# A change to a kernel

A Trainium2 kernel in raw Bass. Each change is traced through the code before it is run; then its result is given, and at the end why.

## The inputs

From the reference program:

~~~python
D_MODEL = 2048
BATCH = 1
SEQ = 256
DEPTH = 2
N_MIXERS = 4
DEEPNORM_ALPHA = (2.0 * DEPTH) ** 0.25
DEEPNORM_BETA = (8.0 * DEPTH) ** -0.25
LN_EPS = 1e-5
D_FF = 4 * D_MODEL
NEG_INF = -1e30
LRU_WIDTH = D_MODEL
LRU_BLOCKS = 8
LRU_BLOCK_W = LRU_WIDTH // LRU_BLOCKS
CONV_WIDTH = 4
LRU_C = 8.0
ATTN_HEAD_DIM = 128
ATTN_HEADS = D_MODEL // ATTN_HEAD_DIM
MOBA_BLOCK = 256
MOBA_TOPK = 3
MOBA_Q_CHUNK = 16
ROPE_THETA = 500000.0
ROPE_DIM = ATTN_HEAD_DIM // 4
RWKV_HEAD_DIM = 64
RWKV_HEADS = D_MODEL // RWKV_HEAD_DIM
RWKV_DECAY_LORA = 96
RWKV_AAA_LORA = 96
RWKV_GATE_LORA = 256
RWKV_LNX_EPS = 64e-5
POOL_WINDOWS = (2, 4, 8, 16)
POOL_GROUPS = len(POOL_WINDOWS)
POOL_GROUP_W = D_MODEL // POOL_GROUPS
kernel_name = "hybrid_rglru_moba_rwkv7_pool_deepnorm"
~~~

The reference program's inputs, by name, type and shape:

~~~text
x: float32 [1, 256, 2048]
ln_g: float32 [2, 2, 2048]
ln_b: float32 [2, 2, 2048]
mlp_w1: float32 [2, 2048, 8192]
mlp_w2: float32 [2, 8192, 2048]
rg_w_in: float32 [1, 2048, 4096]
rg_conv_w: float32 [1, 4, 2048]
rg_conv_b: float32 [1, 2048]
rg_gate_a_w: float32 [1, 8, 256, 256]
rg_gate_a_b: float32 [1, 8, 256]
rg_gate_x_w: float32 [1, 8, 256, 256]
rg_gate_x_b: float32 [1, 8, 256]
rg_lambda: float32 [1, 2048]
rg_w_out: float32 [1, 2048, 2048]
moba_w_qkv: float32 [1, 2048, 6144]
moba_w_out: float32 [1, 2048, 2048]
rwkv_mu: float32 [0, 6, 2048]
rwkv_w_rkv: float32 [0, 3, 2048, 2048]
rwkv_w0: float32 [0, 2048]
rwkv_w_w1: float32 [0, 2048, 96]
rwkv_w_w2: float32 [0, 96, 2048]
rwkv_a0: float32 [0, 2048]
rwkv_a_w1: float32 [0, 2048, 96]
rwkv_a_w2: float32 [0, 96, 2048]
rwkv_g_w1: float32 [0, 2048, 256]
rwkv_g_w2: float32 [0, 256, 2048]
rwkv_k_k: float32 [0, 2048]
rwkv_k_a: float32 [0, 2048]
rwkv_r_k: float32 [0, 32, 64]
rwkv_lnx_g: float32 [0, 2048]
rwkv_lnx_b: float32 [0, 2048]
rwkv_w_out: float32 [0, 2048, 2048]
pool_w: float32 [0, 4, 512, 512]
pool_scale: float32 [0, 2048]
~~~

## The kernel

This version passes the check below. Parts that the changes do not touch are left out, as marked.

~~~python
from contextlib import ExitStack
import numpy as np
import concourse.bass as bass
from concourse import mybir
F32 = mybir.dt.float32
F32R = mybir.dt.float32r
ALU = mybir.AluOpType
ACT = mybir.ActivationFunctionType
AX_X = mybir.AxisListType.X
P = 128
T = 256
D = 2048
NC = D // P
HALVES = T // P
GROUP = 4
NG = NC // GROUP
COLS = GROUP * P
KCH = 2
BLOCKS = NC // KCH
BLK = KCH * COLS
SPLITS = 4
AHEAD = 4
# ... lines 23 to 26 left out
CONV = 4
# ... lines 28 to 36 left out
B_G = B_GATES + BLOCKS
B_RO = B_G + NG * BLOCKS
B_MLP0 = B_RO + NG * BLOCKS
B_QKV = B_MLP0 + 2 * SLABS * NG * BLOCKS
B_MO = B_QKV + 3 * NG * BLOCKS
B_MLP1 = B_MO + NG * BLOCKS
B_END = B_MLP1 + 2 * SLABS * NG * BLOCKS
SLAB_BLOCKS = 2 * NG * BLOCKS
T_U, T_G, T_RO, T_MLP0, T_MO, T_MLP1 = 0, 4, 8, 12, 44, 48
R_X, R_CONV, R_RO, R_LN0, R_SQ0, R_LN1, R_ATT, R_LN2, R_SQ1 = 0, 8, 16, 24, 32, 64, 72, 80, 88
# ... lines 47 to 52 stand in the diff
                rope, out):
    with ExitStack() as ctx:
        def sb(name, shape, dt=F32):
            return ctx.enter_context(nc.sbuf_tensor(name, shape, dt))
        def sem(name):
            return ctx.enter_context(nc.semaphore(name))
        xin = sb("xin", [P, NC, 2, T], F32R)
        hid = sb("hid", [P, NC, 2, T], F32R)
        acc = sb("acc", [P, NC, T])
        f1 = sb("f1", [P, NC * T])
        f2 = sb("f2", [P, NC * T])
        f3 = sb("f3", [P, NC * T])
        e1 = sb("e1", [P, GROUP, T])
        e2 = sb("e2", [P, GROUP, T])
        wst = sb("wst", [P, BLOCKS, BLK])
        wh = sb("wh", [P, SPLITS, BLK], F32R)
        wl = sb("wl", [P, SPLITS, BLK], F32R)
        prm = sb("prm", [P, 256])
        ident = sb("ident", [P, P])
        eps = sb("eps", [P, 1])
        ones = sb("ones", [P, P])
        maskt = sb("maskt", [P, 3 * P])
        ropet = sb("ropet", [32, 2, T])
        small = sb("small", [P, 8, NC])
        stat = sb("stat", [P, 4, 8])
        ps = ctx.enter_context(nc.psum_tensor("ps", [P, 8, 512], F32))
        u3 = f1[:, :].rearrange("p (c t) -> p c t", t=T)
        r3 = f2[:, :].rearrange("p (c t) -> p c t", t=T)
        i3 = f3[:, :].rearrange("p (c t) -> p c t", t=T)
        qg = f1[:, 0:1024].rearrange("p (c t) -> p c t", t=T)
        kg = f1[:, 1024:2048].rearrange("p (c t) -> p c t", t=T)
        vg = f1[:, 2048:3072].rearrange("p (a n) -> p a n", a=HALVES)
        rot = f1[:, 3072:4096].rearrange("p (c t) -> p c t", t=T)
# ... lines 86 to 93 stand in the diff
        prm_loaded = sem("prm_loaded")
        wh_done = sem("wh_done")
        wl_done = sem("wl_done")
        mm_done = sem("mm_done")
        pair_ready = sem("pair_ready")
        psum_free = sem("psum_free")
        xt_done = sem("xt_done")
        xt_hi = sem("xt_hi")
# ... lines 102 to 121 left out
        prod_done = sem("prod_done")
        prod_hi = sem("prod_hi")
        acc_half = sem("acc_half")
        pool_sum = sem("pool_sum")
        acc_ready = sem("acc_ready")
        sq_hl = sem("sq_hl")
        sq_val = sem("sq_val")
        sq_hi = sem("sq_hi")
# ... lines 130 to 149 stand in the diff
        scores_done = sem("scores_done")
        att_link = sem("att_link")
        bias_ready = sem("bias_ready")
        exp_done = sem("exp_done")
        p_ready = sem("p_ready")
        v_stored = sem("v_stored")
        pt_done = sem("pt_done")
        pt_copied = sem("pt_copied")
        pv_done = sem("pv_done")
        pv_hi = sem("pv_hi")
        out_t = sem("out_t")
        out_copied = sem("out_copied")
# ... lines 162 to 169 stand in the diff
            return w.rearrange("(b k p) n -> b p k n", k=KCH, p=P)[:, :, :, bass.ds(first, COLS)]
        block = ctx.enter_context(nc.Block())
        @block.sync
        def _(sp):
            def load_block(src, kb, b):
                if b is not None:
                    sp.wait_ge(wl_done, b - (BLOCKS - 1))
                sp.dma_start(wst[:, kb, :].rearrange("p (k n) -> p k n", k=KCH), src)\
                  .then_inc(stage_full[kb], 16)
            def load_turn(w, col, b):
                col = sp.snap(col)
                src = cols_of(w, col)
                for kb in range(BLOCKS):
                    load_block(src[kb], kb, b + kb)
            w_in = rg_w_in[0]
            first = cols_of(w_in, D)
            x_tok = f1[:, :].rearrange("p (a n) -> p a n", a=HALVES)
            for kb in range(BLOCKS):
                if kb < NG:
                    sp.dma_start(x_tok[:, :, kb * COLS:(kb + 1) * COLS],
                                 x[0].rearrange("(a p) n -> p a n", p=P)[:, :, kb * COLS:(kb + 1) * COLS])\
                      .then_inc(x_loaded[kb], 16)
                load_block(first[kb], kb, None)
            with sp.Fori(1, NG) as t:
                load_turn(w_in, D + t * COLS, B_U + t * BLOCKS)
            for gb in range(BLOCKS):
                w = (rg_gate_a_w, rg_gate_x_w)[(gb // 2) % 2]
                n0 = (gb // 4) * 4 + (gb % 2) * 2
                sp.wait_ge(wl_done, B_GATES + gb - (BLOCKS - 1))
# ... lines 199 to 201 left out
            with sp.Fori(0, NG) as t:
                load_turn(w_in, t * COLS, B_G + t * BLOCKS)
            with sp.Fori(0, NG) as t:
                load_turn(rg_w_out[0], t * COLS, B_RO + t * BLOCKS)
            def load_mlp(layer, b0):
                with sp.Fori(0, SLABS) as s:
# ... lines 208 to 211 left out
                    with sp.Fori(0, NG) as t:
                        b = b0 + NG * BLOCKS + s * SLAB_BLOCKS + t * BLOCKS
                        slab = sp.snap(s + 0)
                        col = sp.snap(t * COLS)
                        for kb in range(BLOCKS):
                            src = w2[bass.ds(slab, 1), kb * KCH * P:(kb + 1) * KCH * P,
# ... lines 218 to 228 left out
            for g in range(NG):
                sp.wait_ge(out_copied, g + 1)
                sp.dma_start(out[0].rearrange("(a p) n -> p a n", p=P)[:, :, g * COLS:(g + 1) * COLS],
                             o3[:, :, g * COLS:(g + 1) * COLS]).then_inc(stored, 16)
            sp.wait_ge(stored, 16 * NG)
        @block.gpsimd
        def _(pool):
            pool.memset(ident[:, :], 0.0).then_inc(consts, 1)
            pool.memset(ones[:, :], 1.0 / D).then_inc(consts, 1)
            pool.memset(maskt[:, :], 0.0).then_inc(consts, 1)
            pool.wait_ge(consts, 3)
            pool.affine_select(out=ident[:, :], in_=ident[:, :], compare_op=ALU.not_equal, fill=1.0,
                               base=0, pattern=[[-1, P]], channel_multiplier=1).then_inc(consts, 1)
            for lo, base, n in ((0, 0, P), (P, P, 2 * P)):
                pool.affine_select(out=maskt[:, lo:lo + n], in_=maskt[:, lo:lo + n],
# ... lines 244 to 246 left out
            for g in range(NG):
                rows = slice(g * GROUP, (g + 1) * GROUP)
                if g >= 1:
                    pool.wait_ge(ui_ready, g)
                pool.tensor_tensor(e1[:, :, :], hid[:, rows, 0, :], hid[:, rows, 1, :], ALU.add)\
                    .then_inc(ui_sum, 1)
                pool.wait_ge(ui_sum, g + 1)
                pool.tensor_tensor(i3[:, rows, :], i3[:, rows, :], e1[:, :, :], ALU.mult)\
                    .then_inc(ui_ready, 1)
            for g in range(NG):
                rows = slice(g * GROUP, (g + 1) * GROUP)
                pool.wait_ge(rec_link, g + 1)
                pool.wait_ge(ui_ready, g + 1)
                pool.tensor_tensor(i3[:, rows, :], i3[:, rows, :], r3[:, rows, :], ALU.mult)\
                    .then_inc(b_ready, 1)
            def residual(use, ready):
                for g in range(NG):
                    rows = slice(g * GROUP, (g + 1) * GROUP)
                    pool.wait_ge(pair_ready, ready + 2 * g + 2)
                    pool.tensor_tensor(acc[:, rows, :], xin[:, rows, 0, :], xin[:, rows, 1, :],
                                       ALU.add).then_inc(pool_sum, 1)
# ... lines 268 to 300 stand in the diff
                    turn(src, j, b + j * BLOCKS, ready)
            def input_group(g):
                pe.wait_ge(x_loaded[g], 16)
                if g >= 2:
                    pe.wait_ge(pair_ready, 2 * (g - 1))
                for k in range(GROUP):
                    for h in range(HALVES):
                        c = g * GROUP + k
                        mm = pe.transpose(xt_bank(g)[:, k, h * P:(h + 1) * P],
                                          f1[:, h * D + c * P:h * D + (c + 1) * P], ident[:, :])
                mm.then_inc(xt_done, 1)
            def parameters():
                pe.wait_ge(prm_loaded, 16 * 8)
                pe.wait_ge(pair_ready, R_X + 6)
                for k in range(2):
                    mm = pe.transpose(ps[:, 4, k * P:(k + 1) * P], f2[:, k * P:(k + 1) * P], ident[:, :])
                mm.then_inc(prm_t, 1)
# ... lines 318 to 320 left out
            turn(xin, 0, B_U, R_X, {2: lambda: input_group(2), 4: lambda: input_group(3), 6: parameters})
            pe.wait_ge(prm_ready, 1)
            turn(xin, 1, B_U + BLOCKS, R_X)
            pair(xin, B_U + 2 * BLOCKS, R_X, T_U + 2)
            for gt in range(4):
                dst = banks(gt % 2)
                if gt < 2:
                    pe.wait_ge(psum_free, T_G + gt - 1)
                else:
                    pe.wait_ge(sig_done, gt - 1)
                pe.wait_ge(pair_ready, R_CONV + 4 * (gt // 2) + 4)
                for half in range(2):
                    gb = 2 * gt + half
                    pe.wait_ge(wl_done, B_GATES + gb + 1)
                    s = gb % SPLITS
                    for nl in range(2):
                        n = (gt // 2) * 4 + half * 2 + nl
                        for vc in range(2):
                            o = half * 4 + nl * 2 + vc
                            o_ap = dst[:, o // 2, (o % 2) * T:(o % 2 + 1) * T]
                            for kk in range(2):
                                w = slice((nl * 2 + kk) * LRU_W + vc * P, (nl * 2 + kk) * LRU_W + (vc + 1) * P)
                                c = 2 * n + kk
                                pe.matmul(o_ap, wh[:, s, w], hid[:, c, 0, :], start=(kk == 0), stop=False)
                                pe.matmul(o_ap, wh[:, s, w], hid[:, c, 1, :], start=False, stop=False)
                                mm = pe.matmul(o_ap, wl[:, s, w], hid[:, c, 0, :], start=False,
                                               stop=(kk == 1))
                    mm.then_inc(mm_done, 1)
            pe.wait_ge(sig_done, 3)
            with pe.Fori(0, NG // 2) as h:
                for j in range(2):
                    if j == 1:
                        pe.wait_ge(sig_done, 4)
                    pe.wait_ge(psum_free, h * 2 + (T_G + j - 1))
                    turn(xin, j, B_G + h * (2 * BLOCKS) + j * BLOCKS, R_X)
            def last_pair(src, b, ready, free, n):
                def shift():
# ... lines 358 to 376 stand in the diff
            def mlp(b0, ready_x, ready_h, free, n):
                def w1(s, slabs_blocks, slabs_turns):
                    with pe.Fori(0, NG // 2) as h:
                        pair(xin, b0 + slabs_blocks + h * (2 * BLOCKS), ready_x, free + slabs_turns + h * 2)
                with pe.Fori(0, SLABS - 1) as s:
                    w1(s, s * SLAB_BLOCKS, s * (2 * NG))
                    with pe.Fori(0, NG // 2) as h:
                        pair(hid, b0 + NG * BLOCKS + s * SLAB_BLOCKS + h * (2 * BLOCKS),
                             ready_h + s * (2 * NG), free + NG + s * (2 * NG) + h * 2)
# ... lines 386 to 388 left out
                free_out = free + NG + s * 2 * NG
                pair(hid, out, ready_h + s * (2 * NG), free_out)
                last_pair(hid, out + 2 * BLOCKS, ready_h + s * (2 * NG), free_out + 2, n)
            out_unit(B_RO, R_RO, T_RO, 0)
            mlp(B_MLP0, R_LN0, R_SQ0, T_MLP0, 1)
            with pe.Fori(0, NG // 2) as it:
                for j in range(2):
                    g = it * 2 + j
                    X, Y = banks(j), banks(1 - j)
                    b = B_QKV + it * (6 * BLOCKS) + j * (3 * BLOCKS)
                    turn(xin, j, b, R_LN1)
                    pe.wait_ge(pair_ready, it * 4 + (2 * j + R_ATT))
                    turn(xin, 1 - j, b + BLOCKS, R_LN1)
                    pe.wait_ge(qk_ready, it * 4 + 2 * j + 1)
                    for kb in range(BLOCKS):
                        if kb == BLOCKS // 2:
                            pe.wait_ge(qk_ready, it * 4 + 2 * j + 2)
                            for h in range(GROUP):
                                pe.matmul(Y[:, h, 0:P], qg[:, h, 0:P], kg[:, h, 0:P], start=True, stop=True)
                                mm = pe.matmul(Y[:, h, P:3 * P], qg[:, h, P:T], kg[:, h, :],
                                               start=True, stop=True)
                            mm.then_inc(scores_done, 1)
                        pe.wait_ge(wl_done, b + 2 * BLOCKS + kb + 1)
                        s = kb % SPLITS
                        for kk in range(KCH):
                            c = kb * KCH + kk
                            w = slice(kk * COLS, (kk + 1) * COLS)
                            for a in range(HALVES):
                                tok = slice(a * P, (a + 1) * P)
                                pe.matmul(X[:, a, :], xin[:, c, 0, tok], wh[:, s, w], start=(c == 0), stop=False)
                                pe.matmul(X[:, a, :], xin[:, c, 1, tok], wh[:, s, w], start=False, stop=False)
                                mm = pe.matmul(X[:, a, :], xin[:, c, 0, tok], wl[:, s, w], start=False,
                                               stop=(c == NC - 1))
                        mm.then_inc(mm_done, 1)
                    pe.wait_ge(p_ready, g + 1)
                    for h in range(GROUP):
                        for k in range(3):
                            mm = pe.transpose(Y[:, h, k * P:(k + 1) * P], prob[:, h, k * P:(k + 1) * P],
                                              ident[:, :])
                        mm.then_inc(pt_done, 1)
                    pe.wait_ge(v_stored, g + 1)
                    for h in range(GROUP):
                        pe.wait_ge(pt_copied, it * (2 * GROUP) + j * GROUP + h + 1)
                        o_ap = X[:, 2 + h // 2, (h % 2) * T:(h % 2 + 1) * T]
                        pe.matmul(o_ap, vg[:, 0, h * P:(h + 1) * P], probt[:, h, 0:2 * P],
                                  start=True, stop=False)
                        mm = pe.matmul(o_ap[:, P:T], vg[:, 1, h * P:(h + 1) * P], probt[:, h, 2 * P:3 * P],
                                       start=False, stop=True)
                    mm.then_inc(pv_done, 1)
            out_unit(B_MO, R_ATT, T_MO, 2)
# ... lines 439 to 452 stand in the diff
            for dst, n, src in ((f2[0:64, 0:P], 64, ln_g), (f2[64:128, 0:P], 64, ln_b)):
                act.dma_start(dst, src.rearrange("a b (c p) -> (a b c) p", p=P)).then_inc(prm_loaded, 16)
            act.dma_start(f2[0:64, P:2 * P], rg_conv_w.rearrange("l k (c p) -> (l k c) p", p=P))\
               .then_inc(prm_loaded, 16)
            act.dma_start(f2[64:80, P:2 * P], rg_conv_b.rearrange("l (c p) -> (l c) p", p=P))\
               .then_inc(prm_loaded, 16)
            act.dma_start(f2[80:96, P:2 * P], rg_gate_a_b.rearrange("l n (c p) -> (l n c) p", p=P))\
# ... lines 460 to 465 left out
            def split_hi(b, turn_no, off):
                kb = off % BLOCKS
                act.wait_ge(stage_full[kb], turn_no * 16 + 16 * (off // BLOCKS + 1))
                if not (isinstance(b, int) and b + off < SPLITS):
                    act.wait_ge(mm_done, b + (off - (SPLITS - 1)))
                act.activation(wh[:, off % SPLITS, :], wst[:, kb, :], ACT.Copy).then_inc(wh_done, 1)
            def splits(b, turn_no, lo=AHEAD, hi=AHEAD + BLOCKS):
                for off in range(lo, hi):
                    split_hi(b, turn_no, off)
            def take_hl(half, b, dst, done):
                act.wait_ge(mm_done, b + BLOCKS)
                act.activation(dst, banks(half)[:, :, T:2 * T], ACT.Copy).then_inc(done, 1)
            act.wait_ge(consts, 3)
            act.activation(eps[:, :], ones[:, 0:1], ACT.Copy, scale=LN_EPS * D).then_inc(eps_ready, 1)
            for g in range(NG):
                act.wait_ge(xt_done, g + 1)
                act.activation(xin[:, g * GROUP:(g + 1) * GROUP, 0, :], xt_bank(g), ACT.Copy).then_inc(xt_hi, 1)
                splits(0, 0, *FIRST[g])
            def conv_hi_part(g):
                act.wait_ge(conv_link, (g + 1) * CONV)
                act.activation(hid[:, g * GROUP:(g + 1) * GROUP, 0, :], e1[:, :, :], ACT.Copy)\
                   .then_inc(conv_hi, 1)
            for t in range(NG):
                b = B_U + t * BLOCKS
                splits(b, t, AHEAD, AHEAD + CONV)
                if t == 1:
                    act.wait_ge(sp_abs, 1)
                    act.activation(small[:, 1, :], small[:, 0, :], ACT.Exp, scale=-1.0).then_inc(sp_exp, 1)
# ... lines 494 to 498 left out
            for gt in range(4):
                splits(B_GATES, B_GATES // BLOCKS, AHEAD + 2 * gt, AHEAD + 2 * gt + 2)
                act.wait_ge(mm_done, B_GATES + 2 * gt + 2)
                dst, bias = ((r3, C_BA), (i3, C_BX))[gt % 2]
# ... lines 503 to 521 left out
            def gelu(g):
                act.wait_ge(psum_free, T_G + g + 1)
                act.activation(acc[:, g * GROUP:(g + 1) * GROUP, :], acc[:, g * GROUP:(g + 1) * GROUP, :],
                               ACT.Gelu_apprx_tanh).then_inc(gelu_done, 1)
            def product_hi(g):
                act.wait_ge(prod_done, g + 1)
                act.activation(hid[:, g * GROUP:(g + 1) * GROUP, 0, :], acc[:, g * GROUP:(g + 1) * GROUP, :],
                               ACT.Copy).then_inc(prod_hi, 1)
# ... lines 530 to 532 left out
            for t in range(NG):
                b, no = B_G + t * BLOCKS, B_G // BLOCKS + t
                off = AHEAD
                for k, (what, g) in enumerate(work[t]):
                    if t < 2 or k % 2 == 0:
                        splits(b, no, off, off + 2)
                        off += 2
                    what(g)
                splits(b, no, off, LATE)
                take_hl(t % 2, b, acc[:, t * GROUP:(t + 1) * GROUP, :], hl_copied)
                splits(b, no, LATE)
            gelu(NG - 1)
            product_hi(NG - 1)
            def last_pair(b, no, free, n, end=False):
                def square(g):
                    act.activation(squares[:, g * GROUP:(g + 1) * GROUP, :],
                                   acc[:, g * GROUP:(g + 1) * GROUP, :], ACT.Square).then_inc(ln_squared, 1)
                splits(b, no, AHEAD, BLOCKS)
                for g in range(2):
                    act.wait_ge(ln_centred, 2 * n + g + 1)
                    square(g)
                splits(b, no, BLOCKS)
                b, no = b + BLOCKS, no + 1
# ... lines 556 to 591 stand in the diff
            def copy_out(g):
                act.wait_ge(out_t, 2 * g + 2)
                act.activation(f2[:, :].rearrange("p (a n) -> p a n", a=HALVES)[:, :, g * COLS:(g + 1) * COLS],
                               banks(0)[:, 2 * (g % 2):2 * (g % 2) + 2, :], ACT.Copy).then_inc(out_copied, 1)
            def out_unit(b0, free, n):
                for j in range(2):
                    splits(b0 + j * BLOCKS, b0 // BLOCKS + j)
                last_pair(b0 + 2 * BLOCKS, b0 // BLOCKS + 2, free + 2, n)
            def mlp(b0, sq, free, n, end=False):
                def w1_turns(s, h):
                    for j in range(2):
                        b = b0 + s * SLAB_BLOCKS + h * (2 * BLOCKS) + j * BLOCKS
                        m = sq + s * NG + h * 2 + j
                        no = b0 // BLOCKS + s * (2 * NG) + h * 2 + j
                        splits(b, no, AHEAD, LATE)
                        take_hl(j, b, e1[:, :, :], sq_hl)
                        splits(b, no, LATE)
                        act.wait_ge(sq_val, m + 1)
                        rows = bass.ds(h * (2 * GROUP) + j * GROUP, GROUP)
                        act.activation(hid[:, rows, 0, :], e2[:, :, :], ACT.Copy).then_inc(sq_hi, 1)
# ... lines 612 to 625 left out
                last_pair(out, out // BLOCKS, free + s * 2 * NG + NG + 2, n, end)
            out_unit(B_RO, T_RO, 0)
            mlp(B_MLP0, 0, T_MLP0, 1)
            with act.Fori(0, NG // 2) as it:
                for j in range(2):
                    g = it * 2 + j
                    b = B_QKV + it * (6 * BLOCKS) + j * (3 * BLOCKS)
                    no = B_QKV // BLOCKS + it * 6 + j * 3
# ... lines 634 to 640 left out
                    for h in range(GROUP):
                        for a, cols in enumerate((slice(0, P), slice(P, 3 * P))):
                            ex = act.activation(prob[:, h, cols], prob[:, h, cols], ACT.Exp, scale=QK_SCALE,
                                                bias=stat[:, h, 2 + a:3 + a], accum_out=stat[:, h, 4 + a:5 + a])
                    ex.then_inc(exp_done, 1)
                    splits(bv, nv, AHEAD + 4, LATE)
                    act.wait_ge(mm_done, bv + BLOCKS)
                    act.activation(vg, banks(j)[:, 0:2, :], ACT.Copy).then_inc(v_stored, 1)
# ... lines 649 to 653 left out
                    act.activation(hid[:, bass.ds(g * GROUP, GROUP), 0, :],
                                   banks(j)[:, 2:4, :].rearrange("p b (c t) -> p (b c) t", t=T),
                                   ACT.Copy).then_inc(pv_hi, 1)
# ... lines 657 to 660 left out
        def _(dve):
            def split_lo(b, off):
                dve.wait_ge(wh_done, b + (off + 1))
                if not (isinstance(b, int) and b + off < SPLITS):
                    dve.wait_ge(mm_done, b + (off - (SPLITS - 1)))
                dve.tensor_tensor(wl[:, off % SPLITS, :], wst[:, off % BLOCKS, :], wh[:, off % SPLITS, :],
                                  ALU.subtract).then_inc(wl_done, 1)
            def splits(b, lo=AHEAD, hi=AHEAD + BLOCKS):
                for off in range(lo, hi):
                    split_lo(b, off)
# ... lines 671 to 673 left out
            for g in range(NG):
                dve.wait_ge(xt_hi, g + 1)
                dve.tensor_tensor(xin[:, g * GROUP:(g + 1) * GROUP, 1, :], xt_bank(g),
                                  xin[:, g * GROUP:(g + 1) * GROUP, 0, :], ALU.subtract)\
                   .then_inc(pair_ready, 2)
                splits(0, *FIRST[g])
            links = [0]
            def link(ins):
                links[0] += 1
                ins.then_inc(sp_link, 1)
# ... lines 684 to 686 left out
            def softplus_abs():
                dve.wait_ge(prm_t, 1)
                dve.tensor_copy(prm[:, :], ps[:, 4, 0:256]).then_inc(prm_ready, 1)
# ... lines 690 to 699 left out
            def softplus_series():
# ... lines 701 to 707 left out
                dve.tensor_scalar(pos4, p, LRU_C / 2, None, ALU.mult).then_inc(sp_ready, 1)
            def conv_step(g, k):
                if k == 0:
                    dve.wait_ge(psum_free, T_U + g + 1)
                    if g >= 1:
                        dve.wait_ge(pair_ready, R_CONV + 2 * g)
                for q in range(GROUP):
                    c = g * GROUP + q
                    col = C_CONVW + (CONV - 1 - k) * NC + c
                    if k == 0:
                        ins = dve.tensor_scalar(e1[:, q, :], u3[:, c, :], prm[:, col:col + 1],
                                                prm[:, C_CONVB + c:C_CONVB + c + 1], ALU.mult, ALU.add)
                    else:
                        ins = dve.scalar_tensor_tensor(out=e1[:, q, k:T], in0=u3[:, c, 0:T - k],
                                                       scalar=prm[:, col:col + 1], in1=e1[:, q, k:T],
                                                       op0=ALU.mult, op1=ALU.add)
                ins.then_inc(conv_link, 1)
            def conv_lo(g):
                rows = slice(g * GROUP, (g + 1) * GROUP)
                dve.wait_ge(conv_hi, g + 1)
                dve.tensor_tensor(hid[:, rows, 1, :], e1[:, :, :], hid[:, rows, 0, :], ALU.subtract)\
                   .then_inc(pair_ready, 2)
            for t in range(NG):
# ... lines 731 to 742 left out
                add_hh(t % 2, u3[:, t * GROUP:(t + 1) * GROUP, :], hl_copied, t + 1).then_inc(psum_free, 1)
# ... lines 744 to 752 left out
            def root(g):
                rows = slice(g * GROUP, (g + 1) * GROUP)
                dve.wait_ge(rec_root, g + 1)
                dve.scalar_tensor_tensor(out=r3[:, rows, :], in0=u3[:, rows, :], scalar=1.0,
                                         in1=r3[:, rows, :], op0=ALU.add, op1=ALU.mult).then_inc(rec_link, 1)
            def states(g):
                dve.wait_ge(b_ready, g + 1)
                for c in range(g * GROUP, (g + 1) * GROUP):
                    ins = dve.tensor_tensor_scan(out=r3[:, c, :], data0=u3[:, c, :], data1=i3[:, c, :],
                                                 initial=0.0, op0=ALU.mult, op1=ALU.add)
                ins.then_inc(h_ready, 1)
            def product(g):
                rows = slice(g * GROUP, (g + 1) * GROUP)
# ... lines 766 to 769 left out
            def product_lo(g):
                rows = slice(g * GROUP, (g + 1) * GROUP)
                dve.wait_ge(prod_hi, g + 1)
                dve.tensor_tensor(hid[:, rows, 1, :], acc[:, rows, :], hid[:, rows, 0, :], ALU.subtract)\
                   .then_inc(pair_ready, 2)
# ... lines 775 to 777 left out
            for t in range(NG):
# ... lines 779 to 792 left out
                add_hh(t % 2, acc[:, t * GROUP:(t + 1) * GROUP, :], hl_copied, T_G + t + 1)\
                    .then_inc(psum_free, 1)
# ... lines 795 to 797 left out
            def add_turn(half, b, rows, n):
                dve.wait_ge(mm_done, b + BLOCKS)
                dve.tensor_tensor(acc[:, rows, :], acc[:, rows, :], banks(half)[:, :, 0:T], ALU.add)\
                   .then_inc(acc_half, 1)
                dve.wait_ge(acc_half, n + 1)
                dve.tensor_tensor(acc[:, rows, :], acc[:, rows, :], banks(half)[:, :, T:2 * T], ALU.add)\
                   .then_inc(psum_free, 1)
            def last_pair(b, use, n0, free, n, end=False):
                rows = [slice(g * GROUP, (g + 1) * GROUP) for g in range(NG)]
                dve.wait_ge(psum_free, free)
                dve.wait_ge(acc_ready, NG * use + NG)
                dve.tensor_reduce(ln_sum, acc[:, 0:2 * GROUP, :].rearrange("p c t -> p t c"), AX_X, ALU.add)\
                   .then_inc(ln_part, 1)
                splits(b, AHEAD, AHEAD + 3)
                dve.wait_ge(ln_mm, 3 * n + 1)
                dve.tensor_scalar(ln_shift, ps[:, 4, 0:T], float(NC) / (2 * GROUP), None, ALU.mult)\
                   .then_inc(ln_shifted, 1)
                dve.wait_ge(ln_shifted, n + 1)
                for g in range(NG):
                    if g == 2:
                        splits(b, AHEAD + 3, AHEAD + 4)
                    dve.tensor_tensor(acc[:, rows[g], :], acc[:, rows[g], :],
                                      ln_shift.unsqueeze(1).to_broadcast([P, GROUP, T]), ALU.subtract)\
                       .then_inc(ln_centred if g < 2 else ln_late, 1)
                splits(b, AHEAD + 4, LATE)
                dve.wait_ge(ln_late, 2 * n + 2)
                add_turn(0, b, rows[2], n0)
                splits(b, LATE)
                b += BLOCKS
                dve.wait_ge(psum_free, free + 1)
                dve.tensor_reduce(ln_sum, acc[:, 0:3 * GROUP, :].rearrange("p c t -> p t c"), AX_X, ALU.add)\
                   .then_inc(ln_sums, 1)
                splits(b, AHEAD, AHEAD + 3)
# ... lines 831 to 893 stand in the diff
                for t in range(2):
                    b = b0 + t * BLOCKS
                    splits(b, AHEAD, LATE)
                    dve.wait_ge(acc_ready, NG * use + t + 1)
                    add_turn(t, b, slice(t * GROUP, (t + 1) * GROUP), n0 + t)
                    splits(b, LATE)
                last_pair(b0 + 2 * BLOCKS, use, n0 + 2, free + 2, n)
            def mlp(b0, sq, use, n0, free, n, end=False):
                def w1_turns(s, h):
                    for j in range(2):
                        b = b0 + s * SLAB_BLOCKS + h * (2 * BLOCKS) + j * BLOCKS
                        m = sq + s * NG + h * 2 + j
                        rows = bass.ds(h * (2 * GROUP) + j * GROUP, GROUP)
                        splits(b, AHEAD, LATE)
                        add_hh(j, e1[:, :, :], sq_hl, m + 1).then_inc(psum_free, 1)
                        dve.wait_ge(psum_free, free + s * (2 * NG) + h * 2 + (j + 1))
                        dve.scalar_tensor_tensor(out=e2[:, :, :], in0=e1[:, :, :], scalar=0.0, in1=e1[:, :, :],
                                                 op0=ALU.max, op1=ALU.mult).then_inc(sq_val, 1)
                        splits(b, LATE)
                        dve.wait_ge(sq_hi, m + 1)
                        dve.tensor_tensor(hid[:, rows, 1, :], e2[:, :, :], hid[:, rows, 0, :], ALU.subtract)\
                           .then_inc(pair_ready, 2)
                def w2_turns(s, h):
                    for j in range(2):
                        b = b0 + NG * BLOCKS + s * SLAB_BLOCKS + h * (2 * BLOCKS) + j * BLOCKS
                        splits(b, AHEAD, LATE)
# ... lines 920 to 922 left out
                        splits(b, LATE)
# ... lines 924 to 940 left out
            with dve.Fori(0, NG // 2) as it:
                for j in range(2):
                    g = it * 2 + j
                    b = B_QKV + it * (6 * BLOCKS) + j * (3 * BLOCKS)
                    for part, dst in enumerate((qg, kg)):
# ... lines 946 to 948 left out
                        add_hh((j, 1 - j)[part], dst, hl_copied, T_RO + n + 1).then_inc(qk_link, 1)
                        dve.wait_ge(qk_link, links + 1)
                        dve.tensor_tensor(cosd[0:32, :, :], dst[0:32, :, :], cos_t, ALU.mult)
                        dve.stream_shuffle(rot[0:32, :, :], dst[0:32, :, :], swap).then_inc(qk_link, 1)
# ... lines 953 to 984 left out
                    rows = bass.ds(g * GROUP, GROUP)
                    dve.tensor_tensor(hid[:, rows, 1, :],
                                      banks(j)[:, 2:4, :].rearrange("p b (c t) -> p (b c) t", t=T),
                                      hid[:, rows, 0, :], ALU.subtract).then_inc(pair_ready, 2)
# ... lines 989 to 1014 left out
~~~

## The check

Each version is built for the chip and then run in the instruction-level simulator with its race detector on. The run must end, and the outputs must be finite and agree with the reference within bounds. A version can fail by a data race, a semaphore race, a deadlock, NaN or inf, wrong values, a read of memory that it has not written, or a refusal by the build. The simulator fills memory that was never written with NaN and refuses most reads of bytes that still belong to an earlier tile. The race detector takes semaphore waits and drains, with what follows from them, as order. Queue order serves between TensorE's matmuls and transposes, except in the row-tile case below; on another engine it does not order a compute instruction's write after an earlier compute instruction's read, whatever the distance. It also counts as data races, when nothing orders them, two engines on one PSUM bank and 32-partition quadrant, reads included; two matmuls from different row tiles of one tiling mode into one bank and quadrant; and two Pool instructions in which different Q7 cores both read or both write the same 16 partitions, the cores being counted from each operand's start partition. A wait on an engine's compute instruction covers its earlier compute instructions. Most reads of SBUF or PSUM bytes last written under another tensor's name are refused, padding included.

## Change 1, to the kernel above

~~~diff
--- before.py
+++ after.py
@@ -47,6 +47,8 @@
 LATE = AHEAD + BLOCKS - 1
 FIRST = ((0, 1), (1, 2), (2, 4), (4, 4))
 STEPS = NC // 2
+DVE_STEPS = 4
+PIECES = ((0, 2), (2, 3), (3, 4))
 C_LNG, C_LNB, C_CONVW, C_CONVB, C_BA, C_BX, C_LAM = 0, 64, 128, 192, 208, 224, 240
 def build_trunk(nc, x, ln_g, ln_b, mlp_w1, mlp_w2, rg_w_in, rg_conv_w, rg_conv_b, rg_gate_a_w,
                 rg_gate_a_b, rg_gate_x_w, rg_gate_x_b, rg_lambda, rg_w_out, moba_w_qkv, moba_w_out,
@@ -86,8 +88,8 @@
         cosd = f2[:, 3072:4096].rearrange("p (c t) -> p c t", t=T)
         prob = f2[:, 0:1536].rearrange("p (h n) -> p h n", n=3 * P)
         probt = f2[:, 1536:3072].rearrange("p (h n) -> p h n", n=3 * P)
-        (ln_shift, ln_sum, ln_sumsq, ln_sum3, ln_sumsq3, ln_sqm, ln_var_t, ln_std, ln_rstd) = \
-            (f3[:, k * T:(k + 1) * T] for k in range(9))
+        (ln_shift, ln_sum, ln_sumsq, ln_pair, ln_pairsq, ln_mean, ln_sqm, ln_var_t, ln_std, ln_rstd) = \
+            (f3[:, k * T:(k + 1) * T] for k in range(10))
         squares = f1[:, :].rearrange("p (c t) -> p c t", t=T)
         stage_full = [sem(f"stage_full{s}") for s in range(BLOCKS)]
         x_loaded = [sem(f"x_loaded{g}") for g in range(NG)]
@@ -130,20 +132,22 @@
         ln_part = sem("ln_part")
         ln_mm = sem("ln_mm")
         ln_shifted = sem("ln_shifted")
+        ln_centred = sem("ln_centred")
         ln_late = sem("ln_late")
-        ln_zero = sem("ln_zero")
-        ln_centred = sem("ln_centred")
         ln_squared = sem("ln_squared")
         ln_sums = sem("ln_sums")
+        piece_mm = sem("piece_mm")
+        piece_half = sem("piece_half")
+        piece_added = sem("piece_added")
+        ln_pairs = sem("ln_pairs")
         ln_sqmean = sem("ln_sqmean")
-        ln_inv = sem("ln_inv")
+        ln_copied = sem("ln_copied")
         ln_var = sem("ln_var")
         ln_root = sem("ln_root")
+        ln_inv = sem("ln_inv")
+        ln_zero = sem("ln_zero")
+        ln_zero_p = sem("ln_zero_p")
         ln_scaled = sem("ln_scaled")
-        ln_value = sem("ln_value")
-        ln_first = sem("ln_first")
-        half_added = sem("half_added")
-        half_done = sem("half_done")
         ln_hi = sem("ln_hi")
         qk_link = sem("qk_link")
         qk_ready = sem("qk_ready")
@@ -162,8 +166,6 @@
         stored = sem("stored")
         def banks(half):
             return ps[:, 4 * half:4 * half + 4, :]
-        def step_of(k):
-            return (e1, e2)[k // 2 % 2][:, 2 * (k % 2):2 * (k % 2) + 2, :]
         def xt_bank(g):
             return ps[:, 4 + 2 * (g % 2):6 + 2 * (g % 2), :].rearrange("p b (c t) -> p (b c) t", t=T)
         def cols_of(w, first):
@@ -268,33 +270,57 @@
                     pool.wait_ge(pool_sum, use * NG + g + 1)
                     pool.tensor_scalar(acc[:, rows, :], acc[:, rows, :], ALPHA, None, ALU.mult)\
                         .then_inc(acc_ready, 1)
+            def norm(n):
+                pool.wait_ge(piece_added, 2 * n + 1)
+                pool.tensor_tensor(ln_pair, acc[:, 12, :], acc[:, 13, :], ALU.add).then_inc(ln_pairs, 1)
+                pool.wait_ge(ln_squared, 6 * n + 4)
+                pool.tensor_tensor(ln_pairsq, squares[:, 12, :], squares[:, 13, :], ALU.add)\
+                    .then_inc(ln_pairs, 1)
+                pool.wait_ge(ln_copied, n + 1)
+                for k in range(DVE_STEPS, STEPS):
+                    at = slice(2 * k, 2 * k + 2)
+                    pool.tensor_tensor(acc[:, at, :], acc[:, at, :],
+                                       ln_mean.unsqueeze(1).to_broadcast([P, 2, T]), ALU.subtract)\
+                        .then_inc(ln_zero_p, 1)
             residual(0, R_RO)
+            norm(0)
             residual(1, R_LN0)
+            norm(1)
             residual(2, R_LN1)
+            norm(2)
             residual(3, R_LN2)
+            norm(3)
         @block.tensor
         def _(pe):
             def turn(src, half, b, ready, between={}, last=False):
                 dst = banks(half)
-                for kb in range(BLOCKS):
+                def tile(c, n):
+                    s = c // KCH % SPLITS
+                    w = slice(c % KCH * COLS + n * P, c % KCH * COLS + (n + 1) * P)
+                    pe.matmul(dst[:, n, :], wh[:, s, w], src[:, c, :, :], start=(c == 0), stop=False)
+                    return pe.matmul(dst[:, n, 0:T], wl[:, s, w], src[:, c, 0, :],
+                                     start=False, stop=(c == NC - 1))
+                whole = BLOCKS - 2 if last else BLOCKS
+                for kb in range(whole):
                     if kb in between:
                         between[kb]()
                     pe.wait_ge(pair_ready, ready + (kb + 1))
                     pe.wait_ge(wl_done, b + kb + 1)
-                    s = kb % SPLITS
-                    tiles = [(kk, n) for kk in range(KCH) for n in range(GROUP)]
-                    if last and kb == BLOCKS - 1:
-                        tiles = [(kk, n) for n in range(GROUP) for kk in range(KCH)]
-                    for kk, n in tiles:
-                        c = kb * KCH + kk
-                        w = slice(kk * COLS + n * P, kk * COLS + (n + 1) * P)
-                        pe.matmul(dst[:, n, :], wh[:, s, w], src[:, c, :, :],
-                                  start=(c == 0), stop=False)
-                        mm = pe.matmul(dst[:, n, 0:T], wl[:, s, w], src[:, c, 0, :],
-                                       start=False, stop=(c == NC - 1))
-                        if last and kb == BLOCKS - 1 and (kk, n) == (1, 1):
-                            mm.then_inc(half_done, 1)
+                    for c in range(kb * KCH, (kb + 1) * KCH):
+                        for n in range(GROUP):
+                            mm = tile(c, n)
                     mm.then_inc(mm_done, 1)
+                if last:
+                    between[whole]()
+                    pe.wait_ge(pair_ready, ready + BLOCKS)
+                    pe.wait_ge(wl_done, b + BLOCKS)
+                    for k, (first, end) in enumerate(PIECES):
+                        for n in range(first, end):
+                            for c in range(whole * KCH, NC):
+                                mm = tile(c, n)
+                        if k < 2:
+                            mm.then_inc(piece_mm, 1)
+                    mm.then_inc(mm_done, 2)
             def pair(src, b, ready, free):
                 for j in range(2):
                     pe.wait_ge(psum_free, free + (j - 1))
@@ -358,19 +384,29 @@
                     pe.wait_ge(psum_free, free)
                     pe.wait_ge(ln_part, n + 1)
                     pe.matmul(ps[:, 4, 0:T], ones[:, :], ln_sum, start=True, stop=True).then_inc(ln_mm, 1)
+                def mean_of(k, what, first=False, end=False):
+                    return pe.matmul(ps[:, k, 0:T], ones[:, :], what, start=first, stop=end)
+                def totals():
+                    pe.wait_ge(psum_free, free + 1)
+                    for k, total in enumerate((ln_sum, ln_sumsq)):
+                        pe.wait_ge(ln_sums, 2 * n + k + 1)
+                        mean_of(k, total, first=True)
                 pe.wait_ge(psum_free, free - 1)
                 turn(src, 0, b, ready, {BLOCKS // 2: shift})
                 pe.wait_ge(psum_free, free)
                 pe.wait_ge(ln_shifted, n + 1)
-                turn(src, 1, b + BLOCKS, ready, last=True)
+                turn(src, 1, b + BLOCKS, ready, {BLOCKS - 2: totals}, last=True)
+                for k, what in enumerate((ln_pair, ln_pairsq)):
+                    pe.wait_ge(ln_pairs, 2 * n + k + 1)
+                    mean_of(k, what)
+                pe.wait_ge(piece_added, 2 * n + 2)
+                mean_of(0, acc[:, 14, :])
+                pe.wait_ge(ln_squared, 6 * n + 5)
+                mean_of(1, squares[:, 14, :])
                 pe.wait_ge(psum_free, free + 2)
-                for k, total in enumerate((ln_sum, ln_sumsq)):
-                    pe.wait_ge(ln_sums, 4 * n + k + 1)
-                    pe.matmul(ps[:, 4 + k, 0:T], ones[:, :], total, start=True, stop=False)
-                for k, total in enumerate((ln_sum3, ln_sumsq3)):
-                    pe.wait_ge(ln_sums, 4 * n + k + 3)
-                    pe.matmul(ps[:, 4 + k, 0:T], ones[:, :], total, start=False, stop=True)\
-                      .then_inc(ln_mm, 1)
+                mean_of(0, acc[:, 15, :], end=True).then_inc(ln_mm, 1)
+                pe.wait_ge(ln_squared, 6 * n + 6)
+                mean_of(1, squares[:, 15, :], end=True).then_inc(ln_mm, 1)
             def out_unit(b, ready, free, n):
                 pair(hid, b, ready, free)
                 last_pair(hid, b + 2 * BLOCKS, ready, free + 2, n)
@@ -439,14 +475,16 @@
             mlp(B_MLP1, R_LN2, R_SQ1, T_MLP1, 3)
             for k in range(STEPS):
                 g = k // 2
-                pe.wait_ge(ln_value, 3 * (STEPS - 1) + k + 1)
+                pe.wait_ge(ln_hi, 3 * NC + 2 * k + 2)
+                if k == 0:
+                    pe.wait_ge(ln_copied, 4)
                 if k % 2 == 0 and g >= 2:
                     pe.wait_ge(out_copied, g - 1)
                 for a in range(HALVES):
                     for q in range(2):
                         to = (k % 2) * 2 + q
                         mm = pe.transpose(banks(0)[:, 2 * (g % 2) + a, to * P:(to + 1) * P],
-                                          step_of(k)[:, q, a * P:(a + 1) * P], ident[:, :])
+                                          acc[:, 2 * k + q, a * P:(a + 1) * P], ident[:, :])
                 mm.then_inc(out_t, 1)
         @block.scalar
         def _(act):
@@ -556,36 +594,28 @@
                 splits(b, no, AHEAD, AHEAD + 2)
                 act.wait_ge(psum_free, free + 1)
                 square(2)
-                splits(b, no, AHEAD + 2, BLOCKS if end else LATE)
-                act.wait_ge(psum_free, free + 2)
-                square(3)
+                splits(b, no, AHEAD + 2, BLOCKS if end else BLOCKS + 2)
+                for k, (first, last) in enumerate(PIECES):
+                    if k < 2:
+                        act.wait_ge(piece_added, 2 * n + k + 1)
+                    else:
+                        act.wait_ge(psum_free, free + 2)
+                    at = slice((NG - 1) * GROUP + first, (NG - 1) * GROUP + last)
+                    act.activation(squares[:, at, :], acc[:, at, :], ACT.Square).then_inc(ln_squared, 1)
                 act.wait_ge(ln_mm, 3 * n + 2)
-                act.activation(ln_sqm, ps[:, 4, 0:T], ACT.Square).then_inc(ln_sqmean, 1)
+                act.activation(ln_sqm, ps[:, 0, 0:T], ACT.Square).then_inc(ln_sqmean, 1)
+                act.activation(ln_mean, ps[:, 0, 0:T], ACT.Copy).then_inc(ln_copied, 1)
                 act.wait_ge(ln_var, n + 1)
                 act.activation(ln_std, ln_var_t, ACT.Sqrt, bias=eps[:, 0:1]).then_inc(ln_root, 1)
                 if not end:
-                    act.wait_ge(ln_first, n + 1)
-                    act.activation(xin[:, 0:2, 0, :], step_of(0), ACT.Copy).then_inc(ln_hi, 1)
-                for k in range(0 if end else 1, STEPS):
-                    act.wait_ge(ln_scaled, n * STEPS + k + 1)
-                    if k >= 4:
-                        if end:
-                            act.wait_ge(out_t, k - 3)
-                        else:
-                            act.wait_ge(pair_ready, (R_LN0, R_LN1, R_LN2)[n] + k - 3)
-                    for q in range(2):
-                        c = n * NC + 2 * k + q
-                        v = act.activation(step_of(k)[:, q, :], acc[:, 2 * k + q, :], ACT.Identity,
-                                           scale=prm[:, C_LNG + c:C_LNG + c + 1],
-                                           bias=prm[:, C_LNB + c:C_LNB + c + 1])
-                    v.then_inc(ln_value, 1)
-                    if end:
-                        if k % 2 and k > 1:
-                            copy_out(k // 2 - 1)
-                        continue
-                    act.wait_ge(ln_value, n * (STEPS - 1) + k)
-                    act.activation(xin[:, 2 * k:2 * k + 2, 0, :], step_of(k), ACT.Copy).then_inc(ln_hi, 1)
-                    if k == 2:
+                    splits(b, no, BLOCKS + 2, LATE)
+                for c in range(NC):
+                    act.wait_ge(ln_scaled, n * NC + c + 1)
+                    act.activation(acc[:, c, :] if end else xin[:, c, 0, :], acc[:, c, :], ACT.Identity,
+                                   bias=prm[:, C_LNB + n * NC + c:C_LNB + n * NC + c + 1]).then_inc(ln_hi, 1)
+                    if end and c % GROUP == 1 and c > GROUP:
+                        copy_out(c // GROUP - 1)
+                    if not end and c == 3:
                         splits(b, no, LATE)
                 if end:
                     copy_out(NG - 1)
@@ -831,63 +861,60 @@
                 dve.wait_ge(ln_squared, NG * n + 3)
                 dve.tensor_reduce(ln_sumsq, squares[:, 0:3 * GROUP, :].rearrange("p c t -> p t c"),
                                   AX_X, ALU.add).then_inc(ln_sums, 1)
-                splits(b, AHEAD + 3, BLOCKS if end else LATE)
-                for k in range(2):
-                    dve.wait_ge(half_done if k == 0 else mm_done, n + 1 if k == 0 else b + BLOCKS)
-                    pair = slice(rows[3].start + 2 * k, rows[3].start + 2 * k + 2)
-                    for col in range(2):
-                        add = dve.tensor_tensor(acc[:, pair, :], acc[:, pair, :],
-                                                banks(1)[:, 2 * k:2 * k + 2, col * T:(col + 1) * T], ALU.add)
-                        if col == 0:
-                            add.then_inc(half_added, 1)
-                            dve.wait_ge(half_added, 2 * n + k + 1)
-                add.then_inc(psum_free, 1)
-                dve.wait_ge(psum_free, free + 2)
-                dve.tensor_reduce(ln_sum3, acc[:, rows[3], :].rearrange("p c t -> p t c"), AX_X, ALU.add)\
-                   .then_inc(ln_sums, 1)
-                dve.wait_ge(ln_squared, NG * n + 4)
-                dve.tensor_reduce(ln_sumsq3, squares[:, rows[3], :].rearrange("p c t -> p t c"),
-                                  AX_X, ALU.add).then_inc(ln_sums, 1)
-                def centre(k):
+                splits(b, AHEAD + 3, BLOCKS if end else BLOCKS + 2)
+                for k, (first, last) in enumerate(PIECES):
+                    if k < 2:
+                        dve.wait_ge(piece_mm, 2 * n + k + 1)
+                    else:
+                        dve.wait_ge(mm_done, b + BLOCKS)
+                    piece = slice(rows[3].start + first, rows[3].start + last)
+                    dve.tensor_tensor(acc[:, piece, :], acc[:, piece, :], banks(1)[:, first:last, 0:T], ALU.add)\
+                       .then_inc(piece_half, 1)
+                    dve.wait_ge(piece_half, 3 * n + k + 1)
+                    dve.tensor_tensor(acc[:, piece, :], acc[:, piece, :],
+                                      banks(1)[:, first:last, T:2 * T], ALU.add)\
+                       .then_inc(piece_added if k < 2 else psum_free, 1)
+                def centre(k, mean):
                     at = slice(2 * k, 2 * k + 2)
                     dve.tensor_tensor(acc[:, at, :], acc[:, at, :],
-                                      ps[:, 4, 0:T].unsqueeze(1).to_broadcast([P, 2, T]), ALU.subtract)\
+                                      mean.unsqueeze(1).to_broadcast([P, 2, T]), ALU.subtract)\
                        .then_inc(ln_zero, 1)
                 def scale(k):
-                    at = slice(2 * k, 2 * k + 2)
-                    dve.wait_ge(ln_zero, STEPS * n + k + 1)
-                    dve.tensor_tensor(acc[:, at, :], acc[:, at, :],
-                                      ln_rstd.unsqueeze(1).to_broadcast([P, 2, T]), ALU.mult)\
-                       .then_inc(ln_scaled, 1)
+                    if k < DVE_STEPS:
+                        dve.wait_ge(ln_zero, DVE_STEPS * n + k + 1)
+                    else:
+                        dve.wait_ge(ln_zero_p, (STEPS - DVE_STEPS) * n + k - DVE_STEPS + 1)
+                    for c in (2 * k, 2 * k + 1):
+                        col = C_LNG + n * NC + c
+                        dve.scalar_tensor_tensor(out=acc[:, c, :], in0=acc[:, c, :], scalar=prm[:, col:col + 1],
+                                                 in1=ln_rstd, op0=ALU.mult, op1=ALU.mult).then_inc(ln_scaled, 1)
                 def lo(k):
-                    dve.wait_ge(ln_hi, n * STEPS + k + 1)
-                    dve.tensor_tensor(xin[:, 2 * k:2 * k + 2, 1, :], step_of(k), xin[:, 2 * k:2 * k + 2, 0, :],
-                                      ALU.subtract).then_inc(pair_ready, 1)
+                    for c in (2 * k, 2 * k + 1):
+                        dve.wait_ge(ln_hi, n * NC + c + 1)
+                        col = C_LNB + n * NC + c
+                        ins = dve.scalar_tensor_tensor(out=xin[:, c, 1, :], in0=acc[:, c, :],
+                                                       scalar=prm[:, col:col + 1], in1=xin[:, c, 0, :],
+                                                       op0=ALU.add, op1=ALU.subtract)
+                    ins.then_inc(pair_ready, 1)
+                dve.wait_ge(psum_free, free + 2)
+                dve.wait_ge(ln_mm, 3 * n + 2)
+                centre(0, ps[:, 0, 0:T])
                 dve.wait_ge(ln_sqmean, n + 1)
                 dve.wait_ge(ln_mm, 3 * n + 3)
-                dve.tensor_tensor(ln_var_t, ps[:, 5, 0:T], ln_sqm, ALU.subtract).then_inc(ln_var, 1)
-                centre(0)
+                dve.tensor_tensor(ln_var_t, ps[:, 1, 0:T], ln_sqm, ALU.subtract).then_inc(ln_var, 1)
+                dve.wait_ge(ln_copied, n + 1)
+                centre(1, ln_mean)
                 dve.wait_ge(ln_root, n + 1)
                 dve.reciprocal(ln_rstd, ln_std).then_inc(ln_inv, 1)
                 dve.wait_ge(ln_inv, n + 1)
-                scale(0)
-                if not end:
-                    dve.wait_ge(ln_scaled, STEPS * n + 1)
-                    for q in range(2):
-                        col = n * NC + q
-                        v = dve.tensor_scalar(step_of(0)[:, q, :], acc[:, q, :],
-                                              prm[:, C_LNG + col:C_LNG + col + 1],
-                                              prm[:, C_LNB + col:C_LNB + col + 1], ALU.mult, ALU.add)
-                    v.then_inc(ln_first, 1)
-                for k in range(1, STEPS):
-                    centre(k)
-                    if not end and k == 1:
-                        lo(0)
+                for k in range(STEPS):
                     scale(k)
-                    if not end and k >= 2:
-                        lo(k - 1)
-                    if not end and k == 3:
-                        splits(b, LATE)
+                    if not end and k != 1:
+                        lo(k - 1 if k else 0)
+                    if 1 <= k < DVE_STEPS - 1:
+                        centre(k + 1, ln_mean)
+                    if not end and k in (1, 2):
+                        splits(b, BLOCKS + 1 + k, BLOCKS + 2 + k)
                 if not end:
                     lo(STEPS - 1)
             def out_unit(b0, use, n0, free, n):
~~~

### Trace

1. Hunks in order.
- Constants `DVE_STEPS = 4`, `PIECES`.
- f3 views grow to ten: `ln_pair`, `ln_pairsq`, `ln_mean` are new, in columns 768 to 1535 of 4096.
- Semaphores added: `piece_mm`, `piece_half`, `piece_added`, `ln_pairs`, `ln_copied`, `ln_zero_p`; `ln_value`, `ln_first`, `half_added`, `half_done` go.
- `step_of` removed.
- Pool `norm(n)`: sums of chunks 12 and 13, centring of chunks 8 to 15.
- PE `turn`: the last two blocks are issued per piece; `mm_done` +2.
- PE `last_pair`: statistics move from banks 4, 5 to banks 0, 1, with `totals` at kb 6.
- PE output transposes read `acc`, waiting on `ln_hi` and `ln_copied`.
- ACT: three piece squares, a copy of the mean, one Identity per chunk.
- DVE: piece adds, new `centre`, `scale`, `lo`.

2. `ln_squared` counts. ACT increments per call: `square(0)`, `square(1)`, `square(2)`, then three pieces, so 6 per call where there were 4. Call n runs from 6n to 6n+6; square(2) lands at 6n+3. Pool waits `6 * n + 4` (piece 0, chunks 12, 13). PE waits `6 * n + 5` and `6 * n + 6` (chunks 14, 15). These three match the new count.

3. The DVE context line is unchanged: `dve.wait_ge(ln_squared, NG * n + 3)`, ahead of `tensor_reduce(ln_sumsq, squares[:, 0:3 * GROUP, :]...)`. Does it still cover square(2)? With NG = 4:
- n = 0: waits 3, needs 3. Covered.
- n = 1: waits 7, needs 9. Value 7 is only square(0) of this call.
- n = 2: waits 11, needs 15. Value 11 was reached in call 1.
- n = 3: waits 15, needs 21. Value 15 was reached in call 2.

4. Does another wait give the order? In front of the reduce DVE has `wait_ge(psum_free, free + 1)`, its own increment, the `ln_sum` reduce, and `splits(b, AHEAD, AHEAD + 3)` with offsets 4, 5, 6. Each `split_lo` waits `wh_done >= b + off + 1`, an ACT increment, which covers earlier ACT instructions. ACT order in the second turn: `splits(b, no, AHEAD, AHEAD + 2)` (offsets 4, 5), `wait_ge(psum_free, free + 1)`, `square(2)`, then `splits(b, no, AHEAD + 2, ...)` starting at offset 6. DVE's `split_lo(b, 6)` waits `wh_done >= b + 7`, posted by `split_hi` offset 6, issued after square(2). So squares 0 to 2 are complete before DVE passes that wait, and the reduce comes after it. The stale count of step 3 is redundant; the read of `squares[:, 0:12]` stays ordered for every n. Each ACT increment adds 1 from one engine, so values 7, 11, 15 each have a single producer.

5. `totals` at `between[6]`. It writes banks 0, 1 after `psum_free >= free + 1`, DVE's last read of banks 0 to 3 in `add_turn(0, ...)`. It waits `ln_sums` 2n+1, 2n+2; DVE now posts two per call, which agrees. Deadlock? The `ln_sumsq` reduce needs `split_lo` offset 6, waiting `mm_done >= b + 3`; PE has posted b+6 by then. PE next waits `wl_done >= b + 8`, offset 7, needing `mm_done >= b + 4`. No cycle. DVE offsets 8, 9 need `mm_done` b+5, b+6, both posted before the pieces.

6. `mm_done` +2 skips b+7. Offsets 10 and 11 wait b+7 and b+8; both are met by the one jump, which also covers slots 2, 3 of `wh`/`wl` (c = 12 to 15, s = 2, 3). ACT splits: 4, 5; 6 to 9; 10; 11. DVE: 4 to 6; 7 to 9; 10 at k = 1; 11 at k = 2. Each once. ACT offset 11 follows c = 3, needing `ln_scaled` from scale(1), which precedes DVE offset 10.

7. Pieces in PSUM. Piece 0 is banks 4, 5, piece 1 bank 6, piece 2 bank 7; DVE reads pieces 0 and 1 after `piece_mm` 2n+1, 2n+2 while PE writes a later bank, and piece 2 after `mm_done >= b + 8`. Accumulation in banks 0, 1: `start=True` in `totals`, then pair, chunk 14, chunk 15. The Trainium skill, page "PSUM — Partial Sum Buffer", states that a first matmul clears bits in its own bank only, and no start touches banks 0, 1 between. Sum 0 to 11, plus 12+13, 14, 15: all sixteen chunks.

8. Bank 0 readers. After `ln_mm >= 3 * n + 2`, posted by `mean_of(0, acc[:, 15, :], end=True)`, ACT runs `act.activation(ln_sqm, ps[:, 0, 0:T], ACT.Square)` and `act.activation(ln_mean, ps[:, 0, 0:T], ACT.Copy)`. DVE runs `wait_ge(psum_free, free + 2)`, `wait_ge(ln_mm, 3 * n + 2)`, `centre(0, ps[:, 0, 0:T])`. Is DVE's read ordered against ACT's two reads?
- DVE after ACT: DVE waits `ln_sqmean` and `ln_copied` only after centre(0). Its last ACT-side wait is `wh_done` for offset 9 (7 when `end`), issued before the piece squares. `ln_mm` 3n+2 follows PE's wait on `ln_squared` 6n+5, which covers ACT only up to the square of chunk 14.
- ACT after DVE: ACT waits `psum_free >= free + 2`, DVE's piece-2 add, which precedes centre(0), then `ln_mm`. Its next DVE wait is `ln_var`, after both reads.
For n = 0 both engines are released by `ln_mm` = 2 and read bank 0 on all 128 partitions, so all four quadrants. In the old code `centre(0)` came after `wait_ge(ln_sqmean, n + 1)`; that order is gone. The same PSUM page states that two engines on one bank and quadrant collide, a ScalarE read with a VectorE read included, and the check counts it as a data race. Nothing printed orders the pair.

9. `centre(0)` writes `acc[:, 0:2]`. Earlier readers: ACT square(0), covered through step 4; DVE's `ln_sum` reduce, covered via PE's `ln_sums` wait and `ln_mm`. Closed.

10. Pool `norm`. `ln_pair` write against PE's read of the previous call: ordered through `ln_mm`, ACT, `ln_copied`. Centring of chunks 8 to 15 waits `ln_copied`, after ACT's piece squares and PE's reads of chunks 14, 15. `ln_zero_p` counts 4 per call, matching `4n + k - 3`. The Pool instructions use all 128 partitions from partition 0, so each core keeps its own 16. All operands are SBUF.

11. `lo` schedule: k = 0 gives lo(0), k = 1 none, k = 2 to 7 give lo(1) to lo(6), then lo(7): eight `pair_ready` increments as before. `ln_hi` is 16 per call; the output wait 48 + 2k + 2 matches. The next turn's write to bank 0 follows lo(0), after `ln_copied`. Legality of an fp32r output from Identity and `scalar_tensor_tensor`: the Trainium skill does not say; no printed line shows a refusal.

12. Weighing. The stale `ln_squared` count closes through `wh_done >= b + 7`. Counts agree and no cycle appears. The unordered ACT and DVE reads of PSUM bank 0 stand in every call, first at n = 0, and depend on no schedule for detection. The forecast is a failure by a data race, a PSUM bank conflict on bank 0.

Verdict before the run: it fails with a data race (chance of passing: 4 in 100).

### Result

The version failed with a data race.

~~~text
PsumBankConflict: PSUM bank conflict (core 0): Activation READ(ps) and the earlier DVE READ(ps) both use PSUM bank 0, partitions 0-31, and nothing orders them: the earlier instruction is DVE instruction #255 and engine Activation is only synchronized with DVE instructions through #254.
Prior Instruction I-10505 : DVE TensorTensor wait:S[ln_mm]>=2 out=[dt.float32@acc_set:[[4096, 128], [1, 512]]] in=[dt.float32@acc_set:[[4096, 128], [1, 512]], dt.float32@ps_set:[[4096, 128], [0, 2], [1, 256]]] op=AluOpType.subtract  update:S[ln_zero]++1
Current Instruction I-8263 : ACT Activation wait:S[ln_mm]>=2 out=[dt.float32@f3_set+1536:[[4096, 128], [1, 256]]] in=[dt.float32@ps_set:[[4096, 128], [1, 256]], 0, 1, 0] func=ActivationFunctionType.Square  update:S[ln_sqmean]++1
Prior Instruction Traceback:
  File 
~~~

## Trying a fix

Step 8 found this. The prior instruction is DVE's centre(0), waiting on ln_mm>=2 and incrementing ln_zero; the current one is ACT's Square into ln_sqm. ACT is synchronized only through DVE #254, and the prior is #255. DVE has to pass ln_copied before its bank 0 read, since ln_sqmean would leave the Copy uncovered.

~~~diff
--- before.py
+++ after.py
@@ -899,4 +899,5 @@
                 dve.wait_ge(psum_free, free + 2)
                 dve.wait_ge(ln_mm, 3 * n + 2)
+                dve.wait_ge(ln_copied, n + 1)
                 centre(0, ps[:, 0, 0:T])
                 dve.wait_ge(ln_sqmean, n + 1)
~~~

ln_copied comes from ACT's second and last read of bank 0, so both reads precede centre(0) in every call. ACT posts it before waiting on ln_var, so the added wait closes no cycle, and no count changes. The next PE write to bank 0 still follows through pair_ready or ln_hi. The remaining risk is a fault hidden behind the first in the piecewise splits, the Pool work or left-out lines; the printed orders appear closed. Chance of passing: 88 in 100.

The patched version passed the check.

The run confirms that `dve.wait_ge(ln_copied, n + 1)` before `centre(0, ps[:, 0, 0:T])` closes the conflict; the patched version was not run on a chip. The patch cures the fault and keeps the read from PSUM. It gives up the overlap of `centre(0)` with ACT's two reads and leaves the later, equal wait redundant. ACT could instead wait for `ln_zero` to reach `DVE_STEPS * n + 1` before its Square; no run tested that.

## Why change 1 failed

The rule comes from the check and from the Trainium skill, page "PSUM — Partial Sum Buffer": two engines may not access one bank and quadrant at once, reads against reads included. Before the change `centre(0)` also read the mean from PSUM, but behind `dve.wait_ge(ln_sqmean, n + 1)`.

A chip would be harmed where the reads overlap: that page reports status 1004 and mostly wrong data for colliding readers (not run for this kernel).

The trace in hindsight. Step 8 decided it and holds. The stale `NG * n + 3` wait of steps 3 and 4 is covered by `wh_done >= b + 7`, and the patched version keeps it and passes. The doubt in step 11 about fp32r outputs is settled for the build, which accepted them. Step 8 did not need any left-out line.

To carry over. When a change moves a PSUM access ahead of a wait, list every access to that bank and 32-partition quadrant and find, for each two on different engines, an order that the waits give, directly or through a third engine. A matmul semaphore that releases both engines gives none between them. Two reads conflict as well; a wait on the last read of the other engine orders the pair, and an SBUF copy for the second reader removes it.
